# A change to a kernel

A Trainium2 kernel in raw Bass. Each change is traced through the code before it is run; then its result is given, and at the end why.

## The inputs

From the reference program:

~~~python
D_MODEL = 2048
BATCH = 1
SEQ = 256
DEPTH = 1
HEAD_DIM = 128
N_ATTN_HEADS = 8
ATTN_WIDTH = N_ATTN_HEADS * HEAD_DIM
CONV_CHANNELS = D_MODEL - ATTN_WIDTH
CONV_GROUPS = 8
MIX_WIDTH = ATTN_WIDTH + CONV_CHANNELS
IN_COLS = 3 * ATTN_WIDTH + 2 * CONV_CHANNELS
MOBA_BLOCK = 256
MOBA_TOPK = 3
Q_CHUNK = 64
CONV_WIDTH = 31
D_FF = 4 * D_MODEL
RMS_EPS = 1e-6
LN_EPS = 1e-5
DEPTH_2 = 2
GRID_W = 64
CTX_LEN = 256
HALF_DIM = HEAD_DIM // 2
AXIS_FREQS = HEAD_DIM // 4
ROPE_THETA = 10000.0
N_HEADS_A = 8
N_KV_A = 2
N_HEADS_B = 8
N_KV_B = 2
G_A = N_HEADS_A // N_KV_A
G_B = N_HEADS_B // N_KV_B
Q_BLOCK = 128
WINDOW = 128
BAND = Q_BLOCK + 2 * WINDOW
ATTN_SCALE = HEAD_DIM ** -0.5
NEG_INF = -1e30
Q_W = (N_HEADS_A + N_HEADS_B) * HEAD_DIM
KV_A_W = N_KV_A * HEAD_DIM
KV_B_W = N_KV_B * HEAD_DIM
KV_W = 2 * KV_A_W + 2 * KV_B_W
ATTN_WIDTH_2 = Q_W
EVEN_IN = Q_W + KV_W + ATTN_WIDTH_2
POOL_WIDTH = D_MODEL
POOL_SIZES = (2, 4, 8, 16)
N_POOL_GROUPS = len(POOL_SIZES)
EPS = 1e-6
def setup_inputs(seed=0):
    out = dict(first_inputs(seed))
    for name, value in second_inputs(seed + 1).items():
        if name != "x":
            out[name + "_2"] = value
    return out
def setup_inputs(seed=0):
    import zlib
    import numpy as np
    out = dict(_drawn_inputs(seed))
    spreads = {}
    factors = {'g_mix_pre': 2.945,
     'b_glu': 3.598,
     'ln_conv_g': 3.406,
     'ln_conv_b': 4.214,
     'g_mix_post': 3.649,
     'g_ffn_pre': 4.186,
     'g_ffn_post': 4.714,
     'ev_mod_b_2': 3.235,
     'ev_pre_g_2': 5.105,
     'ev_post_g_2': 22.478,
     'ev_q_norm_2': 8.0,
     'ev_k_norm_2': 8.0,
     'ev_sink_2': 8.0,
     'od_mod_b_2': 4.494,
     'od_pre_g_2': 4.745,
     'od_post_g_2': 23.053,
     'od_pool_scale_2': 3.255}
    for name, (base, spread) in spreads.items():
        noise = np.random.default_rng([zlib.crc32(name.encode()), seed]).standard_normal(out[name].shape)
        drawn = base * np.exp(spread * noise) if base else spread * noise
        out[name] = __import__('jax').numpy.asarray(drawn.astype(out[name].dtype))
    for name, factor in factors.items():
        out[name] = (out[name] * factor).astype(out[name].dtype)
    return out
~~~

## The kernel

This version passes the check below. Parts that the changes do not touch are left out, as marked.

~~~python
import math
from contextlib import ExitStack
import numpy as np
import concourse.bass as bass
import concourse.mybir as mybir
F32 = mybir.dt.float32
F32R = mybir.dt.float32r
ACT = mybir.ActivationFunctionType
ALU = mybir.AluOpType
AX = mybir.AxisListType
P = 128
T = 256
TT = T // P
D = 2048
KT = D // P
BW = 512
NBLK = D // BW
STEPS = 8
KPS = KT // STEPS
SLOTS = 4
FT = BW // P
HEADS = 8
HD = 128
CONV_TILES = 8
TAPS = 31
# ... lines 26 to 29 left out
POOL_PAD = 16
# ... lines 31 to 38 left out
BLOCK, ACC = {}, {}
_b = _a = 0
for _name, _nb, _na in PRODUCTS:
    BLOCK[_name], ACC[_name] = _b, _a
    _b, _a = _b + _nb, _a + _na
LAST_BLOCK = _b - 1
# ... lines 45 to 65 left out
COLS = [("g_mix_pre", 16), ("b_glu", 16), ("b_dw", 8), ("ln_g", 8), ("ln_b", 8), ("g_ffn_pre", 16),
        ("c", 16), ("c_ctx", 16), ("ev_mod_b", 48), ("ev_pre_g", 16), ("ev_post_g", 16),
        ("od_mod_b", 48), ("od_pre_g", 16), ("od_post_g", 16), ("pool_scale", 16), ("sink", 8),
        ("slope", 8), ("w_dw", CONV_TILES * TAPS)]
# ... lines 70 to 76 left out
R0, R1, R2, R3, SCRATCH = 0, 4096, 8192, 10240, 11264
HPAD = T + PAD
UPAD = T + 2 * POOL_PAD
def build_program(nc, io, out):
# ... lines 81 to 85 left out
    with ExitStack() as ctx:
        def sb(name, shape, dt=F32):
            return ctx.enter_context(nc.sbuf_tensor(name, shape, dt))
        def sem(name):
            return ctx.enter_context(nc.semaphore(name))
        raw = sb("raw", [P, 4, 4, BW])
        w_hi = sb("w_hi", [P, SLOTS, KPS, BW], F32R)
        w_lo = sb("w_lo", [P, SLOTS, KPS, BW], F32R)
# ... lines 94 to 96 left out
        a_hi, a_lo = a_pair[:, 0], a_pair[:, 1]
        b_hi = sb("b_hi", [P, KT, T], F32R)
        b_lo = sb("b_lo", [P, KT, T], F32R)
# ... lines 100 to 102 left out
        ones = sb("ones", [P, P])
# ... lines 104 to 114 left out
        sums = sb("sums", [P, 5, TT])
# ... lines 116 to 120 left out
        ln_rstd = sb("ln_rstd", [P, T])
        EV_GATE, EV_SHIFT, EV_SHIFT_C, EV_SCALE, EV_SCALE_C, OD_SHIFT, OD_SCALE, OD_GATE = range(8)
        banks = ctx.enter_context(nc.psum_tensor("banks", [P, 8, 512], F32))
        aux = banks[:, 4:8, :]
        two_banks = [banks[:, 2 * i:2 * i + 2, :].rearrange("p a n -> p (a n)") for i in range(4)]
        acc = two_banks[:2]
# ... lines 127 to 129 left out
        def outer_acc(g, bi):
            return two_banks[bi if g < FF_GROUPS - 1 or bi < 3 else 0]
        h_dram = nc.dram_tensor("h_spill", (T, D), F32, kind="Internal").ap()
        gate_dram = nc.dram_tensor("gate_rows", (2, D), F32, kind="Internal").ap()
        def view(off, *shape):
            n = math.prod(shape)
            v = scratch[:, off:off + n]
            if len(shape) == 2:
                v = v.rearrange("p (a b) -> p a b", a=shape[0])
            elif len(shape) == 3:
                v = v.rearrange("p (a b c) -> p a b c", a=shape[0], b=shape[1])
            return v
        Y = view(R0, TT, D)
        X = view(R1, TT, D)
        grow = view(R2, D)
        xy_junk = view(R3 + 512, 512).bitcast(mybir.dt.bfloat16).rearrange("p (t n) -> p t n", t=TT)
        junk = view(R3, 512).bitcast(mybir.dt.bfloat16).rearrange("p (t n) -> p t n", t=TT)
        qk_T = view(R0, 2 * HEADS, T)
        conv_in = view(R1, CONV_TILES, HPAD)
        v_tok1 = view(R1 + CONV_TILES * HPAD, TT, HEADS * HD)
        o = R1 + CONV_TILES * HPAD + TT * HEADS * HD
        sig = view(o, FT, T)
        prob1 = view(o, 2, 3 * P)
        rstd_b = ln_rstd[:].unsqueeze(1).to_broadcast([P, FT, T])
        token_diag = ln_rstd[:].rearrange("p (t n) -> p t n", t=TT)
        score1 = [aux[:, i, P:4 * P] for i in range(2)]
        seen = [slice(0, P), slice(P, 3 * P)]
        prob_T1 = view(o + 4 * T, 3 * P)
        out_acc = [acc[0][:, :], acc[1][:, :], aux[:, 0:2, :].rearrange("p a n -> p (a n)"), acc[1][:, :]]
        ln_mean = aux[:, 2, 0:T]
        ln_var = aux[:, 3, 0:T]
# ... lines 161 to 166 stand in the diff
        ff_sum = Y
        relu = view(R2, FT, T)
        hid = view(R2 + FT * T, FT, T)
        q_T = view(R0, 16, T)
        k_T = view(R1, 4, 512)
        v_tok2 = view(R1 + 2048, 4, 512)
        q_sb = [view(R2 + 1024 * i, 1024) for i in range(2)]
        kB_sb = view(R2 + 2048, 1024)
# ... lines 175 to 178 left out
        kv_acc = [(acc[0][:, :], aux_high), (acc[1][:, :], acc[0][:, :])]
        CTX_PAIRS = ((0, 1, 2, 3), (4, 5, 6, 7))
        prob2 = mod_sum[:, 1, :].rearrange("p (b t k) -> p b t k", b=2, t=TT)
        prob_T2 = view(R2, 4, T)
        q_stage2 = view(R2 + 1024, 2, T)
        v_stage2 = view(R2 + 1536, 4, HD)
        z_gate = view(R2 + 2048, FT, T)
        score2 = [aux[:, 0:2, :].rearrange("p a n -> p (a n)"), acc[1][:, :]]
        gated = view(R2, FT, T)
        mod_tmp = view(R2 + 2048, 4, T)
        silu_g = view(R0, KT, T)
        u_low = view(R0 + 1024, FT, T)
        u_pad = view(R2, FT, UPAD)
        win_a = view(R2 + FT * UPAD, FT, UPAD)
        win_b = mod_sum[:, 1, 0:FT * UPAD].rearrange("p (c t) -> p c t", c=FT)
        pooled = view(R0, FT, T)
# ... lines 195 to 204 left out
        split_done = sem("split_done")
        step_done = sem("step_done")
        acc_free = sem("acc_free")
# ... lines 208 to 219 left out
        tile_done = sem("tile_done")
# ... lines 221 to 225 left out
        dve_self = sem("dve_self")
# ... lines 227 to 234 left out
        rstd_row = sem("rstd_row")
        rstd_ready = sem("rstd_ready")
        a_ready = sem("a_ready")
        ones_ready = sem("ones_ready")
        u_low_out = sem("u_low_out")
        u_summed = sem("u_summed")
# ... lines 241 to 246 stand in the diff
        ln_act = sem("ln_act")
        conv_hi = sem("conv_hi")
        conv_ready = sem("conv_ready")
        heads_hi = sem("heads_hi")
        heads_ready = sem("heads_ready")
        q_staged = sem("q_staged")
# ... lines 253 to 266 left out
        y_squared = sem("y_squared")
# ... lines 268 to 276 left out
        hid_ready = sem("hid_ready")
# ... lines 278 to 291 left out
        p_ready = sem("p_ready")
# ... lines 293 to 304 left out
        def _(sp):
            def gate_to_rows(i):
                sp.wait_ge(gate_out, 16 * (i + 1))
                sp.dma_start(grow, gate_dram[i].partition_broadcast(P)).then_inc(grow_in, 16)
            def load_block(b, w, row_tile, column, quarters=range(4)):
                for q in quarters:
                    sp.wait_ge(split_done, 8 * b + 2 * q + 2)
                    sp.dma_start(raw[:, q], w[:, row_tile(4 * q), column]).then_inc(raw_in[q], 16)
            def rows(first=0):
                return lambda k: slice(first + k, first + k + 4)
            sp.dma_start(X[:, 0, :], io["x"][0:P, :]).then_inc(x_first[0], 16)
            for n in range(2):
                half = slice(D // 2 * n, D // 2 * (n + 1))
                sp.dma_start(X[:, 1, half], io["x"][P:2 * P, half]).then_inc(x_first[1 + n], 16)
# ... lines 319 to 323 left out
            for n, c0 in enumerate((4096, 3072, 4096 + BW, 3072 + BW)):
                load_block(BLOCK["u"] + n, W, rows(), slice(c0, c0 + BW), range(0 if n else 1, 4))
# ... lines 326 to 330 left out
            with sp.Fori(0, 2) as half:
                for part in range(3):
                    load_block(BLOCK["qkv"] + 3 * half + part, W, rows(), bass.ds(BW * half + 1024 * part, BW))
            W = weights["w_out"]
            for u, (column, quarter) in enumerate(OUT_UNITS):
                sp.wait_ge(split_done, 8 * BLOCK["out"] + (2 * u + 2 if u < 4 else 8 + UNIT_ENDS[u - 4]))
                sp.dma_start(raw[:, u % 4], W[:, 4 * quarter:4 * quarter + 4, BW * column:BW * (column + 1)]
                             ).then_inc(raw_in[u % 4], 16)
                if u == 8:
                    sp.wait_ge(heads_ready, 8)
                    sp.dma_start(grow, io["g_mix_post"].partition_broadcast(P)).then_inc(grow_in, 16)
                if u == 11:
                    sp.wait_ge(conv_ready, 8)
                    sp.dma_start(X, tok(io["x"])).then_inc(x_in, 16)
# ... lines 345 to 358 left out
            sp.wait_ge(hid_ready, 4 * FF_GROUPS)
            sp.dma_start(grow, io["g_ffn_post"].partition_broadcast(P)).then_inc(grow_in, 16)
# ... lines 361 to 366 left out
            for n in range(2):
# ... lines 368 to 370 left out
                sp.dma_start(tok(h_dram)[:, :, half], X[:, :, half]).then_inc(h_out, 16)
                sp.dma_start(Y[:, :, half], tok(io["ctx"])[:, :, half]).then_inc(x_in, 16)
# ... lines 373 to 385 left out
            sp.dma_start(X, tok(h_dram)).then_inc(x_in, 16)
# ... lines 387 to 397 left out
            sp.wait_ge(p_ready, 4)
# ... lines 399 to 402 left out
            for c in range(NBLK):
                part = slice(BW * c, BW * (c + 1))
                sp.wait_ge(h_ready[0], 3 * NBLK + c + 1)
                sp.dma_start(out[0:P, part], X[:, 0, part]).then_inc(out_done, 16)
            sp.wait_ge(out_done, 16 * TT * NBLK)
        @block.gpsimd
        def _(pool):
            nc.gpsimd.memset(ones[:], 1.0).then_inc(ones_ready, 1)
# ... lines 411 to 432 left out
            pool.wait_ge(split_done, 8 + 4)
# ... lines 434 to 462 left out
        def _(act):
# ... lines 464 to 476 left out
            def block_done(b):
                act.wait_ge(step_done, 4 + 8 * (b + 1))
# ... lines 479 to 482 left out
            def sums_of_squares(src, product, tiles=range(TT)):
                for tt in tiles:
                    nc.scalar.activation(product[:, tt, :], src[:, tt, :], ACT.Square, accum_out=norm_s[:, tt:tt + 1]).then_inc(ssq_ready, 1)
# ... lines 486 to 498 left out
            def norm_scaled(m, scale, hi, pairs):
                for j in pairs:
                    act.wait_ge(tr_done, KT // 2 * m + j + 1)
                    for k in (2 * j, 2 * j + 1):
                        nc.scalar.activation(hi[:, k, :], norm_bank(m, k), ACT.Copy, scale=scale[:, k:k + 1]).then_inc(norm_hi, 1)
            def first_column(m, scale, shift, hi):
# ... lines 505 to 510 left out
                nc.scalar.activation(hi[:, 1, :], mod_tmp[:, 1, :], ACT.Copy).then_inc(pair_tmp, 1)
            def pair_modulated(m, scale, shift, hi, pairs):
                for j in pairs:
# ... lines 514 to 522 left out
                    if j % 2 == 0:
                        act.wait_ge(norm_tmp, NORM_TMP0[m] + j)
                        nc.scalar.activation(hi[:, 2 * j:2 * j + 2, :], mod_tmp[:, 2 * j % 4:2 * j % 4 + 2, :], ACT.Copy).then_inc(norm_hi, 2)
            def ctx_pair(j):
# ... lines 527 to 532 left out
                nc.scalar.activation(b_hi[:, 2 * j:2 * j + 2, :], mod_tmp[:, 2 * j % 4:2 * j % 4 + 2, :], ACT.Copy).then_inc(norm_hi, 2)
            def row_block(name, i, par, tiles=range(TT), tiles_done=0):
                act.wait_ge(acc_free, 2 + ACC[name] + i)
                for tt in tiles:
                    if tiles_done and tt == 0:
                        act.wait_ge(tile_done, tiles_done)
# ... lines 539 to 587 left out
            def qkv_read(n):
                half, part = n // 3, n % 3
                block_done(QKV + n)
                a2 = acc[n % 2][:, :]
# ... lines 592 to 610 left out
            def head_read1(h):
# ... lines 612 to 616 left out
                nc.scalar.activation(b_hi[:, h, :], head_o[:, h % 2, :], ACT.Copy).then_inc(heads_hi, 1)
# ... lines 618 to 649 left out
            nc.scalar.activation(conv_sq, conv_y, ACT.Square).then_inc(conv_sq_ready, 1)
            ahead1([34, 35])
            act.wait_ge(ln_act, 1)
            nc.scalar.activation(ln_rstd[:], ln_rstd[:], ACT.Sqrt).then_inc(conv_sq_ready, 1)
            ahead1([36])
            act.wait_ge(ln_act, 2)
            for k in range(CONV_TILES + 1):
                if k < CONV_TILES:
                    nc.scalar.activation(conv_sq[:, k, :], conv_y[:, k, :], ACT.Silu, bias=col("ln_b", k),
                                         scale=col("ln_g", k)).then_inc(conv_sq_ready, 1)
                if k:
                    act.wait_ge(conv_sq_ready, 2 + k)
                    nc.scalar.activation(b_hi[:, HEADS + k - 1, :], conv_sq[:, k - 1, :], ACT.Copy).then_inc(conv_hi, 1)
                if k in (1, 3, 6):
                    ahead1([{1: 37, 3: 38, 6: 39}[k]])
            def out_block(i):
                act.wait_ge(acc_free, 2 + ACC["out"] + i)
                for tt in range(TT):
                    if i == 3 and tt == 0:
                        act.wait_ge(tile_done, 1)
# ... lines 670 to 695 left out
            nc.scalar.activation(ln_rstd[:], aux[:, 0, 0:T], ACT.Copy).then_inc(rstd_ready, 1)
            def ff_hidden(g):
                for bi in range(4):
# ... lines 699 to 704 left out
                    if n:
                        act.wait_ge(hid_ready, n)
                    nc.scalar.activation(hid, wide_low[bi % 2], ACT.Copy).then_inc(low_out, 1)
# ... lines 708 to 710 left out
                    nc.scalar.activation(b_hi[:, 4 * bi:4 * bi + FT, :], relu, ACT.Square).then_inc(hid_hi, 1)
# ... lines 712 to 761 left out
            def q_block(b, par, n):
                block_done(b)
                nc.scalar.activation(q_sb[n % 2], acc[par][:, :], ACT.Copy).then_inc(acc_free, 1)
            def head_squares(src, m):
# ... lines 766 to 768 left out
                nc.scalar.activation(rope_t[0], src, ACT.Square).then_inc(q_sq, 1)
# ... lines 770 to 772 left out
            def q_out(n):
                act.wait_ge(q_tr, n + 1)
                src = acc[1][:, :].rearrange("p (a n) -> p a n", a=2) if n == 5 else aux[:, 0:2, :]
# ... lines 776 to 839 left out
            def z_silu(i):
# ... lines 841 to 843 left out
                nc.scalar.activation(z_gate, acc[0][:, :].rearrange("p (f t) -> p f t", f=FT), ACT.Silu).then_inc(acc_free, 1)
            def z_round(i):
                act.wait_ge(z_mul, i + 1)
                nc.scalar.activation(b_hi[:, span(4 * i, FT), :], q_T[:, span(4 * i, FT), :], ACT.Copy).then_inc(z_hi, 1)
# ... lines 848 to 917 left out
            def u_round(g):
                act.wait_ge(u_pooled, g + 1)
                nc.scalar.activation(b_hi[:, FT * g:FT * (g + 1), :], pooled, ACT.Copy).then_inc(u_hi, 1)
# ... lines 921 to 951 left out
            for g in range(4):
# ... lines 953 to 956 left out
                nc.scalar.activation(a_hi[:, FT * g:FT * (g + 1), :], gated, ACT.Copy).then_inc(p_hi, 1)
# ... lines 958 to 969 left out
            for c in range(NBLK):
                part = slice(BW * c, BW * (c + 1))
                act.wait_ge(h_ready[1], 3 * NBLK + c + 1)
                nc.scalar.dma_start(out[P:2 * P, part], X[:, 1, part]).then_inc(out_done, 16)
        @block.vector
        def _(dve):
            chain = [0]
            def link(ins):
                chain[0] += 1
                ins.then_inc(dve_self, 1)
                dve.wait_ge(dve_self, chain[0])
            def split_lo(b, steps):
                for s in steps:
                    dve.wait_ge(hi_ready, 8 * b + s + 1)
                    nc.vector.tensor_tensor(w_lo[:, s % SLOTS], raw[:, s // 2, KPS * (s % 2):KPS * (s % 2) + KPS, :],
                                            w_hi[:, s % SLOTS].bitcast(F32), ALU.subtract).then_inc(split_done, 1)
# ... lines 986 to 1001 left out
            def block_done(b):
                dve.wait_ge(step_done, 4 + 8 * (b + 1))
# ... lines 1004 to 1022 left out
            def turn_parts(unit, v, part, sums_before, temp, first, count):
                n = TURN_END[unit] - 4 * (MOD_VECTORS[unit] - v)
                for i in range(first, first + count):
# ... lines 1026 to 1034 left out
                    else:
                        nc.vector.tensor_reduce(mod_part[:, part, MH // 32 * half:MH // 32 * (half + 1)],
                                                temp[half].rearrange("p (b j) -> p b j", j=32), AX.X, ALU.add).then_inc(mod_turned, 1)
# ... lines 1038 to 1055 left out
            def norm_scaled(m, scale, hi, lo, pairs):
                for j in pairs:
                    for k in (2 * j, 2 * j + 1):
                        dve.wait_ge(norm_hi, KT * m + (k + 1 if j == 0 else 2 * j + 2))
                        nc.vector.scalar_tensor_tensor(lo[:, k, :], norm_bank(m, k), scale[:, k:k + 1],
                                                       hi[:, k, :].bitcast(F32), ALU.mult, ALU.subtract).then_inc(a_ready, 1)
# ... lines 1062 to 1075 left out
            def first_pair(m, scale, shift, hi, lo):
# ... lines 1077 to 1080 left out
                for k in range(2):
                    if k == 1:
                        dve.wait_ge(pair_tmp, m)
                    nc.vector.tensor_tensor(lo[:, k, :], mod_tmp[:, k, :], hi[:, k, :].bitcast(F32), ALU.subtract).then_inc(a_ready, 1)
# ... lines 1085 to 1108 left out
            def ctx_low(j):
                dve.wait_ge(norm_hi, KT * 3 + 2 * j + 2)
                nc.vector.tensor_tensor(b_lo[:, 2 * j:2 * j + 2, :], mod_tmp[:, 2 * j % 4:2 * j % 4 + 2, :],
                                        b_hi[:, 2 * j:2 * j + 2, :].bitcast(F32), ALU.subtract).then_inc(a_ready, 2)
            dve.sem_inc(split_done, 8)
# ... lines 1114 to 1139 left out
            link(nc.vector.memset(conv_in[:, :, 0:PAD], 0.0))
            tap_now = [0]
            def conv_taps(n):
                for o in range(tap_now[0], min(tap_now[0] + n, CONV_TILES * TAPS)):
                    pair, t, c = o // (2 * TAPS), o % (2 * TAPS) // 2, o % 2
                    ct = 2 * pair + c
                    src, y, w = conv_in[:, ct, t:t + T], conv_y[:, ct, :], col("w_dw", TAPS * ct + t)
                    if t == 0:
                        e = nc.vector.tensor_scalar(y, src, w, col("b_dw", ct), ALU.mult, ALU.add)
                    else:
                        dve.wait_ge(conv_tap, o - 1)
                        e = nc.vector.scalar_tensor_tensor(y, src, w, y, ALU.mult, ALU.add)
                    e.then_inc(conv_tap, 1)
                tap_now[0] += n
            for i in range(2):
# ... lines 1155 to 1171 left out
                link(nc.vector.tensor_tensor(glu, wide_high[1], glu, ALU.add))
# ... lines 1173 to 1178 left out
            def ahead1(f):
                if not 24 <= f < 56:
                    split_lo(QKV + 3 + f // STEPS, [f % STEPS])
# ... lines 1182 to 1184 left out
                nc.vector.tensor_tensor(w_lo[:, f % SLOTS], raw[:, unit % 4, KPS * half:KPS * half + KPS, :],
                                        w_hi[:, f % SLOTS].bitcast(F32), ALU.subtract).then_inc(split_done, 1)
            def softmax1(m):
# ... lines 1188 to 1192 left out
                for tt in range(TT):
                    e = nc.vector.tensor_reduce(soft[:, p, tt:tt + 1], s[:, seen[tt]], AX.X, ALU.max)
# ... lines 1195 to 1197 left out
            def head_low1(h):
                dve.wait_ge(heads_hi, h + 1)
                nc.vector.tensor_tensor(b_lo[:, h, :], head_o[:, h % 2, :], b_hi[:, h, :].bitcast(F32),
                                        ALU.subtract).then_inc(heads_ready, 1)
            def head_slot1(m):
# ... lines 1203 to 1215 left out
                        if k == 2 and m >= 2:
                            head_low1(m - 2)
                else:
                    head_low1(m - 2)
                    if m < 7:
                        conv_taps((CONV_TILES * TAPS - tap_now[0]) // (7 - m))
            softmax1(0)
# ... lines 1223 to 1229 stand in the diff
            dve.wait_ge(ln_centre, 1)
            nc.vector.tensor_tensor(conv_y, conv_y, ln_rstd[:].unsqueeze(1).to_broadcast([P, CONV_TILES, T]),
                                    ALU.subtract).then_inc(ln_centre, 1)
            ahead1(32)
# ... lines 1234 to 1239 stand in the diff
            ahead1(34)
            dve.wait_ge(conv_sq_ready, 2)
            link(nc.vector.reciprocal(ln_rstd[:], ln_rstd[:]))
            nc.vector.tensor_tensor(conv_y, conv_y, ln_rstd[:].unsqueeze(1).to_broadcast([P, CONV_TILES, T]),
                                    ALU.mult).then_inc(ln_act, 1)
            ahead1(35)
            ahead1(36)
            for k in range(CONV_TILES):
                dve.wait_ge(conv_hi, k + 1)
                nc.vector.tensor_tensor(b_lo[:, HEADS + k, :], conv_sq[:, k, :], b_hi[:, HEADS + k, :].bitcast(F32),
# ... lines 1250 to 1253 left out
            def gained(squares, i, source, each_tile=None, tiles=range(TT)):
                for tt in tiles:
                    dve.wait_ge(y_squared, squares + tt + 1)
                    e = nc.vector.tensor_tensor(Y[:, tt, span(BW * i, BW)], source[:, BW * tt:BW * (tt + 1)],
                                                grow[:, span(BW * i, BW)], ALU.mult)
                    if each_tile:
                        e.then_inc(each_tile, 1)
                if not each_tile:
                    if TT - 1 in tiles:
                        e.then_inc(acc_free, 1)
                    else:
                        link(e)
            dve.wait_ge(grow_in, 16)
            for i in range(3):
# ... lines 1268 to 1271 left out
                gained(2 * i, i, out_acc[i])
# ... lines 1273 to 1276 left out
            def post_sums():
                link(nc.vector.tensor_reduce(norm_s[:, 0:2], ssq_part[:, :, 0:NBLK - 1], AX.X, ALU.add))
                nc.vector.tensor_scalar(post_base[:], norm_s[:, 0:2], 1.0 / D, RMS_EPS, ALU.mult, ALU.add).then_inc(var_ready, 1)
            def post_scale(name, tt):
                dve.wait_ge(std_ready, STD[name] + tt)
                link(nc.vector.reciprocal(resid_s[:, tt:tt + 1], norm_s[:, 4 + tt:5 + tt]))
            def add_to_residual(columns, tiles=range(TT), before=1):
                for c in columns:
                    for tt in tiles:
                        part = slice(BW * c, BW * (c + 1))
                        nc.vector.scalar_tensor_tensor(X[:, tt, part], y_part(before, tt, c), resid_s[:, tt:tt + 1], X[:, tt, part],
                                                       ALU.mult, ALU.add).then_inc(h_ready[tt], 1)
            def head_residual(second, tt):
                part = slice(T * second, T * (second + 1))
                e = nc.vector.scalar_tensor_tensor(X[:, tt, part], Y[:, tt, part], resid_s[:, tt:tt + 1], X[:, tt, part],
# ... lines 1292 to 1294 left out
            def gained_products(i, tiles=range(TT), before=1):
                for tt in tiles:
# ... lines 1297 to 1300 left out
                    nc.vector.scalar_tensor_tensor(xy_junk[:, tt, :], y_part(before, tt, i), 2.0, X[:, tt, part], ALU.mult, ALU.mult,
                                                   accum_out=xy_part[:, tt, i:i + 1]).then_inc(xy_done, 1)
            def products_before(squares):
                dve.wait_ge(yy_done, squares)
                dve.wait_ge(xy_done, squares)
                nc.vector.tensor_reduce(sums[:, 1, :], yy_part[:, :, 0:NBLK - 1], AX.X, ALU.add)
                link(nc.vector.tensor_reduce(sums[:, 2, :], xy_part[:, :, 0:NBLK - 1], AX.X, ALU.add))
            def residual_square(name, tt, squares):
# ... lines 1309 to 1312 left out
                link(nc.vector.tensor_scalar(norm_s[:, 2 + tt:3 + tt], xy_part[:, tt, NBLK - 1:NBLK], sums[:, 2, tt:tt + 1], None, ALU.add))
                dve.wait_ge(yy_done, squares)
                link(nc.vector.tensor_scalar(norm_s[:, tt:tt + 1], yy_part[:, tt, NBLK - 1:NBLK], sums[:, 1, tt:tt + 1], r,
                                             ALU.add, ALU.mult))
                nc.vector.tensor_scalar(sums[:, 3, tt:tt + 1], norm_s[:, tt:tt + 1], norm_s[:, 2 + tt:3 + tt], r,
                                        ALU.add, ALU.mult).then_inc(var_ready, 1)
            def residual_squares(name, squares, meanwhile):
# ... lines 1320 to 1322 left out
                link(nc.vector.tensor_tensor(norm_s[:, 2:4], xy_part[:, :, NBLK - 1], sums[:, 2, :], ALU.add))
                meanwhile()
                dve.wait_ge(yy_done, squares)
                for tt in range(TT):
                    e = nc.vector.tensor_scalar(norm_s[:, tt:tt + 1], yy_part[:, tt, NBLK - 1:NBLK], sums[:, 1, tt:tt + 1],
                                                resid_s[:, tt:tt + 1], ALU.add, ALU.mult)
                link(e)
# ... lines 1330 to 1370 left out
            def spread(p, start, end, total, hidden=1, outer=1):
                weight = lambda places: sum(hidden if q // 8 % 8 < 4 else outer for q in places)
                done = lambda q: total * weight(range(start, q)) // weight(range(start, end))
# ... lines 1374 to 1408 left out
            def hidden_low(n):
                bi = n % 4
                dve.wait_ge(hid_hi, n + 1)
                nc.vector.tensor_tensor(b_lo[:, FT * bi:FT * (bi + 1), :], hid,
                                        b_hi[:, FT * bi:FT * (bi + 1), :].bitcast(F32), ALU.subtract).then_inc(hid_ready, 1)
# ... lines 1414 to 1426 left out
            def ff_hidden(g):
                for bi in range(4):
# ... lines 1429 to 1431 left out
                    nc.vector.tensor_tensor(relu, wide_high[bi % 2], hid, ALU.add).then_inc(acc_free, 1)
                    if n == 0:
                        dve.wait_ge(rstd_ready, 1)
                    dve.wait_ge(acc_free, 2 + ACC["ff"] + 8 * g + bi + 1)
                    nc.vector.scalar_tensor_tensor(relu, relu, 0.0, rstd_b, ALU.max, ALU.mult).then_inc(relu_ready, 1)
            def ff_add(g, bi):
                block_done(BLOCK["ff"] + 8 * g + 4 + bi)
                s = ff_sum[:, :, BW * bi:BW * (bi + 1)]
                product = outer_acc(g, bi).rearrange("p (t n) -> p t n", t=TT)
                if g == 0:
                    nc.vector.tensor_copy(s, product).then_inc(acc_free, 1)
                else:
                    dve.wait_ge(acc_free, 2 + ACC["ff"] + 8 * g)
                    nc.vector.tensor_tensor(s, s, product, ALU.add).then_inc(acc_free, 1)
# ... lines 1446 to 1449 left out
            def last_add(n, tiles=range(TT)):
                for tt in tiles:
                    if n == NBLK - 1 and tt == 0:
                        dve.wait_ge(tile_done, 2)
# ... lines 1454 to 1458 left out
            def ff_gained(n, tiles=range(TT)):
                for tt in tiles:
# ... lines 1461 to 1465 left out
                    nc.vector.tensor_tensor(y_part(0, tt, n), part, grow[:, BW * n:BW * (n + 1)], ALU.mult).then_inc(gained_tile, 1)
# ... lines 1467 to 1504 left out
            def rope(src, heads, temps=rope_t):
# ... lines 1506 to 1514 left out
                nc.vector.tensor_tensor(src, t1, t2, ALU.add).then_inc(q_roped, 1)
# ... lines 1516 to 1559 left out
            def z_split(i):
                dve.wait_ge(z_hi, i + 1)
                nc.vector.tensor_tensor(b_lo[:, span(4 * i, FT), :], q_T[:, span(4 * i, FT), :],
                                        b_hi[:, span(4 * i, FT), :].bitcast(F32), ALU.subtract).then_inc(z_ready, 1)
            def head_slots(i, windowed, first=False):
                for j in range(4):
# ... lines 1566 to 1573 left out
                    nc.vector.tensor_reduce(soft[:, p, 0:2], s3, AX.X, ALU.max).then_inc(head_max, 1)
# ... lines 1575 to 1655 left out
            def pool_windows(g):
                size = POOL_SIZES[g]
                bufs = (win_a, win_b)
                def add(level):
                    w, out_of = 2 ** (level + 1), 8 - 2 ** level
                    lo, hi = POOL_PAD - out_of, POOL_PAD + T + out_of
                    src = bufs[(level + 1) % 2] if level else u_pad
                    if level == 0:
                        e = nc.vector.tensor_tensor(bufs[0][:, :, lo:hi], src[:, :, lo - 1:hi - 1], src[:, :, lo:hi], ALU.add)
                    else:
                        e = nc.vector.tensor_tensor(bufs[level % 2][:, :, lo:hi], src[:, :, lo - w // 4:hi - w // 4],
                                                    src[:, :, lo + w // 4:hi + w // 4], ALU.add)
                    link(e)
                def part(m):
# ... lines 1670 to 1678 left out
                    if m == 2:
                        mean = bufs[(levels - 1) % 2][:, :, POOL_PAD:POOL_PAD + T]
                        link(nc.vector.tensor_tensor(mean, mean, inv_cnt[:, g, :].unsqueeze(1).to_broadcast([P, FT, T]), ALU.mult))
                        nc.vector.tensor_tensor(pooled, mean, u_pad[:, :, POOL_PAD:POOL_PAD + T], ALU.subtract).then_inc(u_pooled, 1)
                    if m == 3:
                        dve.wait_ge(u_hi, g + 1)
                        nc.vector.tensor_tensor(b_lo[:, FT * g:FT * (g + 1), :], pooled, b_hi[:, FT * g:FT * (g + 1), :].bitcast(F32),
# ... lines 1686 to 1692 left out
            for n in range(8):
                windows = pool_windows(n - 1) if 1 <= n <= 4 else None
                def beside(m):
# ... lines 1696 to 1702 left out
                if n == 0:
                    for m in range(4):
                        split_lo(BLOCK["odu"] + 1, [m])
                        beside(m)
                else:
                    run_ahead(BLOCK["odu"] + n, beside)
            b = BLOCK["pool"]
            for g in range(4):
# ... lines 1711 to 1719 left out
                if g:
                    dve.wait_ge(p_ready, g)
                for f in range(FT):
                    e = nc.vector.scalar_tensor_tensor(gated[:, f, :], acc[g % 2][:, T * f:T * (f + 1)],
# ... lines 1724 to 1726 left out
                nc.vector.tensor_tensor(a_lo[:, FT * g:FT * (g + 1), :], gated, a_hi[:, FT * g:FT * (g + 1), :].bitcast(F32),
                                        ALU.subtract).then_inc(p_ready, 1)
            for n in range(4):
                b = BLOCK["odo"] + n
                split_lo(b, range(4, 8))
                if b < LAST_BLOCK:
                    split_lo(b + 1, range(4))
                if n == 0:
                    dve.wait_ge(grow_in, 64)
                if n < NBLK - 1:
# ... lines 1737 to 1751 stand in the diff
                first = s == 0 if first is None else first
                for t in range(KPS):
                    k = KPS * s + t
                    if tile_ready:
                        tile_ready(t)
                    for f in range(FT):
                        o = a2[:, T * f:T * (f + 1)]
                        wh = w_hi[:, s % SLOTS, t, P * f:P * (f + 1)]
                        wl = w_lo[:, s % SLOTS, t, P * f:P * (f + 1)]
                        nc.tensor.matmul(o, wh, hi[:, k, :], start=first and t == 0 and f % 2 == 0, stop=False, skip_group_check=True)
                        nc.tensor.matmul(o, wh, lo[:, k, :], start=False, stop=False, skip_group_check=True)
                        last = nc.tensor.matmul(o, wl, hi[:, k, :], start=False, stop=t == KPS - 1, skip_group_check=True)
                return last
            def wide_step(b, s, rows, out, tile_ready=None):
                def both(t):
                    for f in range(FT):
                        e = nc.tensor.matmul(out[:, f, :], w_hi[:, s % SLOTS, t, P * f:P * (f + 1)], rows[:, :, KPS * s + t, :],
                                             start=s == 0 and t == 0, stop=False, skip_group_check=True)
                    return e
                def low(t):
                    for f in range(FT):
                        e = nc.tensor.matmul(out[:, f, T:2 * T], w_lo[:, s % SLOTS, t, P * f:P * (f + 1)], rows[:, 0, KPS * s + t, :],
                                             start=False, stop=s == STEPS - 1 and t == KPS - 1, skip_group_check=True)
                    return e
                if s % 2:
# ... lines 1777 to 1780 left out
                    for t in range(KPS):
                        last = both(t)
                else:
# ... lines 1784 to 1787 left out
                    for t in range(KPS):
                        last = low(t)
                return last
            def wide_product(b, a, region, beside=None):
                pe.wait_ge(acc_free, a + 1)
                for s in range(STEPS):
                    pe.wait_ge(split_done, 8 * b + s + 9)
                    wide_step(b, s, a_pair, wide_acc[region]).then_inc(step_done, 1)
                    if beside:
                        beside(s)
            def step_tokens(b, s, a2, hi, lo, slot=None, tile_ready=None):
                slot = s % SLOTS if slot is None else slot
                for t in range(KPS):
                    k = KPS * s + t
                    if tile_ready:
                        tile_ready(t)
                    for tt in range(TT):
                        o = a2[:, BW * tt:BW * (tt + 1)]
                        ah = hi[:, k, P * tt:P * (tt + 1)]
                        nc.tensor.matmul(o, ah, w_hi[:, slot, t, :], start=s == 0 and t == 0, stop=False, skip_group_check=True)
                        nc.tensor.matmul(o, ah, w_lo[:, slot, t, :], start=False, stop=False, skip_group_check=True)
# ... lines 1809 to 1817 stand in the diff
                            ah = hi[:, k, P * tt:P * (tt + 1)]
                            nc.tensor.matmul(o, ah, w_hi[:, slot, t, :], start=False, stop=False, skip_group_check=True)
                            nc.tensor.matmul(o, ah, w_lo[:, slot, t, :], start=False, stop=False, skip_group_check=True)
                            e = nc.tensor.matmul(o, lo[:, k, P * tt:P * (tt + 1)], w_hi[:, slot, t, :], skip_group_check=True,
                                                 start=False, stop=s == STEPS - 1 and t == KPS - 1)
                        if tt == TT - 1:
# ... lines 1824 to 1837 stand in the diff
                    pe.wait_ge(split_done, 8 * b + s + 9)
                    form(b, s, out, hi, lo).then_inc(step_done, 1)
                    if beside:
                        beside(s)
            def transposes(m, src, groups=range(KT // 2)):
                for j in groups:
                    if m == 3:
# ... lines 1845 to 1850 left out
                    for tt in range(TT):
# ... lines 1852 to 1857 left out
                        for k in range(2):
                            o = norm_bank(m, 2 * j + k)[:, P * tt:P * (tt + 1)]
                            tile = src[:, tt, P * (2 * j + k):P * (2 * j + k + 1)]
# ... lines 1861 to 1865 left out
            def keep_warm(count):
                for _ in range(count):
                    nc.tensor.matmul(aux[:, 2, 0:P], ones[:], ones[:], start=True, stop=True)
            def norm_product(m, b, a, form, lead):
                keep_warm(WARM[m])
                transposes(m, X, range(lead))
                pe.wait_ge(acc_free, a + 1)
                for s in range(STEPS):
                    def tile_ready(t):
                        pe.wait_ge(a_ready, KT * m + KPS * s + t + 1)
                    pe.wait_ge(split_done, 8 * b + s + 9)
                    (wide_step(b, s, a_pair, wide_acc[0], tile_ready) if form is wide_step
                     else form(b, s, acc[0][:, :], a_hi, a_lo, tile_ready=tile_ready)).then_inc(step_done, 1)
                    transposes(m, X, range(s + lead if s == 0 else s + 3, min(s + 4, KT // 2)))
                    if m == 0 and s == STEPS - 1:
                        pe.wait_ge(ident_in, 16)
                    if m == 1 and s == 5:
                        pe.wait_ge(scale_ready, 2 * TT)
                        for tt in range(TT):
                            e = nc.tensor.matmul(aux[:, 0, P * tt:P * (tt + 1)], ones[:], token_diag[:, tt, :], start=True, stop=True)
# ... lines 1886 to 1897 left out
            pe.sem_inc(step_done, SLOTS)
# ... lines 1899 to 1904 left out
            def qkv_step(n, s):
# ... lines 1906 to 1908 left out
                pe.wait_ge(split_done, 8 * b + s + 9)
                form = step_feature if n % 3 < 2 else step_tokens
                form(b, s, acc[n % 2][:, :], a_hi, a_lo).then_inc(step_done, 1)
# ... lines 1912 to 1919 left out
            for n in range(3):
                for s in range(STEPS):
# ... lines 1922 to 1924 left out
            def out_step(n):
                unit, half = OUT_STEPS[n]
                column, quarter = OUT_UNITS[unit]
                s = 2 * quarter + half
                pe.wait_ge(heads_ready if s < 4 else conv_ready, KPS * (s % 4) + KPS)
                if s == 0:
                    if column == 2:
                        pe.wait_ge(exp_done, HEADS)
                    else:
                        pe.wait_ge(acc_free, ACC["out"] + (1, 2, 3, 4)[column])
                pe.wait_ge(split_done, 8 * BLOCK["out"] + n + 9)
                step_tokens(BLOCK["out"], s, out_acc[column], b_hi, b_lo, n % SLOTS).then_inc(step_done, 1)
# ... lines 1937 to 1952 left out
            def head_slot1(m):
# ... lines 1954 to 1956 left out
                    scores1(m + 1)
                if m < 4:
                    for k in range(3):
                        qkv_step(3 + (6 * m + k) // STEPS, (6 * m + k) % STEPS)
                else:
                    out_step(m - 4)
                if m >= 1:
# ... lines 1964 to 1973 stand in the diff
            probs1(HEADS - 1)
            out_step(5)
            weigh_v1(HEADS - 1)
# ... lines 1977 to 1988 stand in the diff
            norm_product(1, BLOCK["ff"], ACC["ff"], wide_step, 2)
            pe.wait_ge(rstd_ready, 1)
            def ff_hidden(g, first):
                for bi in range(first, 4):
                    wide_product(BLOCK["ff"] + 8 * g + bi, ACC["ff"] + 8 * g + bi, bi % 2)
# ... lines 1994 to 2000 stand in the diff
            ff_outer(0, 0)
            def first_hidden(g, unit, vectors, u):
                def beside(s):
                    if s == 3:
                        pe.wait_ge(acc_free, 2 + ACC["ff"] + 8 * g)
                        sum_mod(unit, vectors, u)
                wide_product(BLOCK["ff"] + 8 * g, ACC["ff"] + 8 * g, 0, beside)
# ... lines 2008 to 2017 left out
            def q_transposes(n, tiles):
# ... lines 2019 to 2021 left out
                src = q_sb[n % 2] if n < 5 else kB_sb
                for x, (dst, s) in enumerate(tiles):
                    o = acc[1][:, P * dst:P * (dst + 1)] if n == 5 else aux[:, dst // 4, P * (dst % 4):P * (dst % 4 + 1)]
                    e = nc.tensor.transpose(o, src[:, P * s:P * (s + 1)], ident[:])
# ... lines 2026 to 2028 left out
            for n in range(4):
                def ctx_beside(s):
                    if n < 3 and s in (1, 3, 5, 6):
                        transposes(3, Y, [CTX_PAIRS[n - 1][(s + 1) // 2 - 1 if s < 6 else 3]])
                if n:
                    product(BLOCK["evq"] + n, ACC["evq"] + n, acc[n % 2], step_tokens, a_hi, a_lo, beside=ctx_beside)
                    q_transposes(n - 1, q_tiles)
                else:
                    norm_product(2, BLOCK["evq"], ACC["evq"], step_tokens, 2)
            pe.wait_ge(a_ready, 4 * KT)
            for m in range(2):
# ... lines 2040 to 2042 left out
                for s in range(STEPS):
                    pe.wait_ge(split_done, 8 * b + s + 9)
                    step_tokens(b, s, x_acc, a_hi, a_lo)
                    if m == 1 and s == 0:
                        pe.wait_ge(acc_free, 2 + ACC["evkv"] + 1)
                    step_tokens(b, s, ctx_acc, b_hi, b_lo).then_inc(step_done, 1)
# ... lines 2049 to 2069 left out
            def z_step(i, s):
                pe.wait_ge(split_done, 8 * (Z + i) + s + 9)
                step_feature(Z + i, s, acc[0][:, :], a_hi, a_lo).then_inc(step_done, 1)
# ... lines 2073 to 2098 left out
            with pe.Fori(1, 4) as i:
                head_slots(i)
            prob_transposes(15, 3, 0)
            def last_head(s):
                if s == 0:
                    prob_transposes(15, 3, 1, 0)
                if s == 1:
# ... lines 2106 to 2112 stand in the diff
            norm_product(4, BLOCK["odu"], ACC["odu"], wide_step, 2)
            for g in range(1, 4):
                wide_product(BLOCK["odu"] + g, ACC["odu"] + g, g % 2)
            with pe.Fori(0, 2) as i:
                for par in range(2):
                    wide_product(BLOCK["odg"] + 2 * i + par, ACC["odg"] + 2 * i + par, par)
            b = BLOCK["pool"]
            for g in range(4):
                pe.wait_ge(acc_free, ACC["pool"] + g + 1)
                pe.wait_ge(u_ready, g + 1)
                for x in range(2):
                    s = 2 * g + x
                    pe.wait_ge(split_done, 8 * b + s + 9)
                    step_feature(b, s, acc[g % 2][:, :], b_hi, b_lo, first=x == 0).then_inc(step_done, 1)
                if g == 1:
# ... lines 2128 to 2134 stand in the diff
    dist = np.where(d >= 0, -d, -1e32).astype(np.float32)
    band = np.where(np.abs(d) <= WINDOW, 0.0, -1e30).astype(np.float32)
    freqs = HD // 4
    inv = (np.float32(10000.0) ** (-np.arange(freqs, dtype=np.float32) / np.float32(freqs))).astype(np.float32)
    row = (pos // GRID_W).astype(np.float32)
    column = (pos % GRID_W).astype(np.float32)
    ang = np.concatenate([row[:, None] * inv, column[:, None] * inv], axis=-1).astype(np.float32)
# ... lines 2142 to 2154 left out
def kernel(**inputs):
# ... lines 2156 to 2161 left out
    packed = {
# ... lines 2163 to 2168 left out
        "w_dw": a["w_dw"].reshape(TAPS, CONV_TILES, P).transpose(2, 1, 0).reshape(P, CONV_TILES * TAPS),
# ... lines 2170 to 2188 left out
~~~

## The check

Each version is built for the chip and then run in the instruction-level simulator with its race detector on. The run must end, and the outputs must be finite and agree with the reference within bounds. A version can fail by a data race, a semaphore race, a deadlock, NaN or inf, wrong values, a read of memory that it has not written, or a refusal by the build. The simulator fills memory that was never written with NaN and refuses most reads of bytes that still belong to an earlier tile.

## Change 1, to the kernel above

~~~diff
--- before.py
+++ after.py
@@ -161,6 +161,7 @@
         head_o = table[:, 512:1024].rearrange("p (b t) -> p b t", b=2)
         conv_y = mod_sum[:, 1, :].rearrange("p (c t) -> p c t", c=CONV_TILES)
         conv_sq = view(R1, CONV_TILES, T)
+        conv_half = view(R1, CONV_TILES // 2, T)
         last_gained = mod_sum[:, 1, 0:BW]
         def y_part(before, tt, c):
             return last_gained if before == 0 and (tt, c) == (TT - 1, NBLK - 1) else Y[:, tt, span(BW * c, BW)]
@@ -241,6 +242,7 @@
         sig_ready = sem("sig_ready")
         conv_tap = sem("conv_tap")
         conv_total = sem("conv_total")
+        square_total = sem("square_total")
         conv_sq_ready = sem("conv_sq_ready")
         ln_sum = sem("ln_sum")
         ln_centre = sem("ln_centre")
@@ -1223,7 +1225,11 @@
             for m in range(HEADS):
                 head_slot1(m)
             dve.wait_ge(conv_tap, CONV_TILES * TAPS)
-            nc.vector.tensor_reduce(ln_rstd[:], conv_y.rearrange("p c t -> p t c"), AX.X, ALU.add).then_inc(conv_total, 1)
+            def channels_added(src, done):
+                link(nc.vector.tensor_tensor(conv_half, src[:, 0:4, :], src[:, 4:8, :], ALU.add))
+                link(nc.vector.tensor_tensor(conv_half[:, 0:2, :], conv_half[:, 0:2, :], conv_half[:, 2:4, :], ALU.add))
+                nc.vector.tensor_tensor(ln_rstd[:], conv_half[:, 0, :], conv_half[:, 1, :], ALU.add).then_inc(done, 1)
+            channels_added(conv_y, conv_total)
             ahead1(31)
             dve.wait_ge(ln_sum, 1)
             nc.vector.tensor_scalar(ln_rstd[:], ln_mean, 1.0 / 1024, None, ALU.mult).then_inc(ln_centre, 1)
@@ -1234,6 +1240,8 @@
             head_low1(HEADS - 2)
             ahead1(33)
             head_low1(HEADS - 1)
+            dve.wait_ge(conv_sq_ready, 1)
+            channels_added(conv_sq, square_total)
             halves("ev_gate", 8, 2)
             dve.wait_ge(ln_sum, 2)
             nc.vector.tensor_scalar(ln_rstd[:], ln_var, 1.0 / 1024, LN_EPS, ALU.mult, ALU.add).then_inc(ln_act, 1)
@@ -1737,15 +1745,23 @@
                     gained(2 * (2 * NBLK + n), n, acc[n % 2])
             dve.wait_ge(y_squared, TT * (3 * NBLK - 1))
             post_sums()
-            gained(2 * (3 * NBLK - 1), NBLK - 1, acc[1], None, [0])
+            def last_gains(tt):
+                if tt == 0:
+                    dve.wait_ge(tile_done, 4)
+                else:
+                    block_done(LAST_BLOCK)
+                e = nc.vector.tensor_tensor(Y[:, tt, BW * 3:BW * 4], acc[1][:, BW * tt:BW * (tt + 1)], grow[:, BW * 3:BW * 4], ALU.mult)
+                if tt == TT - 1:
+                    e.then_inc(acc_free, 1)
+                else:
+                    link(e)
+            last_gains(0)
             post_scale("odo", 0)
-            add_to_residual(range(3), [0])
-            gained(2 * (3 * NBLK - 1), NBLK - 1, acc[1], None, [1])
+            add_to_residual(range(NBLK), [0])
+            last_gains(1)
             dve.wait_ge(acc_free, 2 + ACC["odo"] + 4)
             post_scale("odo", 1)
-            add_to_residual([0], [1])
-            add_to_residual([3], [0])
-            add_to_residual(range(1, NBLK), [1])
+            add_to_residual(range(NBLK), [1])
         @block.tensor
         def _(pe):
             def step_feature(b, s, a2, hi, lo, first=None, tile_ready=None):
@@ -1809,9 +1825,11 @@
                         last = nc.tensor.matmul(o, lo[:, k, P * tt:P * (tt + 1)], w_hi[:, slot, t, :], skip_group_check=True,
                                                 start=False, stop=s == STEPS - 1 and t == KPS - 1)
                 return last
-            def last_steps(steps, a2, hi, lo):
+            def last_steps(steps, a2, hi, lo, splits=None):
                 for tt in range(TT):
                     for s, slot in steps:
+                        if splits is not None and tt == 0:
+                            pe.wait_ge(split_done, splits + s)
                         for t in range(KPS):
                             k = KPS * s + t
                             o = a2[:, BW * tt:BW * (tt + 1)]
@@ -1824,14 +1842,13 @@
                             e.then_inc(step_done, 1)
                     if tt < TT - 1:
                         e.then_inc(tile_done, 1)
-            def product(b, a, out, form, hi, lo, ready=None, per=1, base=0, beside=None, by_tile=False):
+            def product(b, a, out, form, hi, lo, ready=None, per=1, base=0, beside=None, by_tile=0):
                 pe.wait_ge(acc_free, a + 1)
                 for s in range(STEPS):
-                    if by_tile and s == STEPS - 2:
+                    if by_tile and s == STEPS - by_tile:
                         if ready is not None:
                             pe.wait_ge(ready, base + (KPS * STEPS - 1) // per + 1)
-                        pe.wait_ge(split_done, 8 * b + STEPS + 8)
-                        last_steps([(s, s % SLOTS), (s + 1, (s + 1) % SLOTS)], out, hi, lo)
+                        last_steps([(x, x % SLOTS) for x in range(s, STEPS)], out, hi, lo, 8 * b + 9)
                         break
                     if ready is not None:
                         pe.wait_ge(ready, base + (KPS * s + KPS - 1) // per + 1)
@@ -1964,10 +1981,6 @@
                     weigh_v1(m - 1)
                 for k in range(3, 6) if m < 4 else ():
                     qkv_step(3 + (6 * m + k) // STEPS, (6 * m + k) % STEPS)
-            def channel_sums(sums, rows):
-                for k in range(CONV_TILES):
-                    e = nc.tensor.matmul(sums, ones[:], rows[:, k, :], start=k == 0, stop=k == CONV_TILES - 1)
-                e.then_inc(ln_sum, 1)
             for m in range(HEADS):
                 head_slot1(m)
             out_step(4)
@@ -1977,12 +1990,12 @@
             pe.wait_ge(prob_T_ready, HEADS)
             pe.wait_ge(conv_total, 1)
             nc.tensor.matmul(ln_mean, ones[:], ln_rstd[:], start=True, stop=True).then_inc(ln_sum, 1)
-            out_step(6)
-            out_step(7)
-            pe.wait_ge(conv_sq_ready, 1)
+            for n in range(6, 9):
+                out_step(n)
+            pe.wait_ge(square_total, 1)
             pe.wait_ge(head_copied, HEADS)
-            channel_sums(ln_var, conv_sq)
-            for n in range(8, 30):
+            nc.tensor.matmul(ln_var, ones[:], ln_rstd[:], start=True, stop=True).then_inc(ln_sum, 1)
+            for n in range(9, 30):
                 out_step(n)
             pe.wait_ge(split_done, 8 * BLOCK["out"] + 31 + 9)
             last_steps([(6, 30 % SLOTS), (7, 31 % SLOTS)], out_acc[3], b_hi, b_lo)
@@ -1994,7 +2007,7 @@
             def ff_outer(g, base, last=False):
                 for bi in range(4):
                     product(BLOCK["ff"] + 8 * g + 4 + bi, ACC["ff"] + 8 * g + 4 + bi, outer_acc(FF_GROUPS - 1 if last else 0, bi),
-                            step_tokens, b_hi, b_lo, hid_ready, FT, base, by_tile=last and bi == 3)
+                            step_tokens, b_hi, b_lo, hid_ready, FT, base, by_tile=2 * (last and bi == 3))
                     if last and bi == 2:
                         sum_mod("ev_scale", 2, 2)
             ff_hidden(0, 1)
@@ -2106,7 +2119,7 @@
                     weigh_v(15, 3)
             for n in range(4):
                 product(BLOCK["evo"] + n, ACC["evo"] + n, acc[(n + 1) % 2], step_tokens, b_hi, b_lo, z_ready, FT, 0,
-                        beside=None if n else last_head, by_tile=n == 3)
+                        beside=None if n else last_head, by_tile=2 * (n == 3))
                 if n == 1:
                     sum_mod("od_scale", 2, 3)
             pe.wait_ge(mod_cols_ready, 4)
@@ -2128,7 +2141,7 @@
                     pe.wait_ge(acc_free, 2 + ACC["pool"])
                     sum_mod("od_gate", 1, 4)
             for n in range(4):
-                product(BLOCK["odo"] + n, ACC["odo"] + n, acc[n % 2], step_tokens, a_hi, a_lo, p_ready, FT, 0, by_tile=n == 3)
+                product(BLOCK["odo"] + n, ACC["odo"] + n, acc[n % 2], step_tokens, a_hi, a_lo, p_ready, FT, 0, by_tile=4 * (n == 3))
 def shape_constants():
     pos = np.arange(T)
     d = pos[:, None] - pos[None, :]
~~~

### Trace

1. Hunks, in order.
 - (a) `conv_half` is a new name on scratch R1, [P,4,T], aliasing the first half of `conv_sq`.
 - (b) New semaphore `square_total`.
 - (c) The DVE channel sum of `conv_y` becomes three adds, ending in `ln_rstd` and `conv_total`.
 - (d) DVE waits `conv_sq_ready` 1, adds `conv_sq` over channels into `ln_rstd`, and increments `square_total`.
 - (e) The tail of DVE uses `last_gains` in place of `gained`, with the residual order regrouped; it touches `acc[1]` (banks 2 and 3), Y, grow, `tile_done`, `step_done` and `acc_free`.
 - (f) `last_steps` gets per-step `split_done` waits, and `by_tile` becomes a count.
 - (g) PE `channel_sums` is removed, `out_step(8)` moves ahead of the variance product, and one matmul makes `ln_var`.
 - (h) `by_tile` values: 2 for ff and evo, 4 for odo.

2. Space for (a). R1 = 4096 and `conv_half` takes 1024 elements, 4096 to 5119. `qk_T` is 16*256 = 4096 elements from 0, so it ends at 4095. `grow` starts at 8192. The bytes belonged to `conv_in`; its readers are the taps, and `dve.wait_ge(conv_tap, CONV_TILES * TAPS)`, 248, stands before the first add. That closes the overwrite.

3. First `channels_added(conv_y, conv_total)`. Add one: channels 0..3 plus 4..7, all 8 covered. Add two: 0..1 plus 2..3 in place, output equal to its first input. Add three: 0 plus 1 into `ln_rstd`. Is each read-after-write on DVE guarded? `link` increments `dve_self` and waits `chain[0]` after adds one and two. The third increments `conv_total`; PE waits it. The operands are fp32 in SBUF with full partitions, hence same start quadrant.

4. Can ACT's Square write `conv_sq` over `conv_half` while add three reads it? Add three completes, then `conv_total`, PE `ln_sum` 1, DVE `dve.wait_ge(ln_sum, 1)`, then `ln_centre` 1 and 2. The subtract of the mean must precede squaring. ACT's wait for it is in left-out lines, but that need existed before the change. The chain covers the new buffer as well.

5. Second call. `conv_half` equals `conv_sq[:, 0:4]`, so add one writes exactly over its in0 while in1 is channels 4..7: element by element, with no shifted overlap. Its writer, ACT Square, increments `conv_sq_ready` to 1, and DVE now waits for that. Later `conv_sq_ready` counts (Sqrt makes 2) come after `ln_act` 1, which DVE gives only after `ln_sum` 2, so the value is unambiguous. Silu's overwrite of `conv_sq` waits `ln_act` 2, after these adds.

6. `ln_rstd` reuse. Readers before the second write: the mean matmul, closed by `ln_sum` 1, and the subtract, closed by `ln_centre` 2 through the Square to `conv_sq_ready` 1. After it: PE waits `square_total` 1, the matmul gives `ln_sum` 2, then DVE rewrites `ln_rstd` after `dve.wait_ge(ln_sum, 2)`. `ln_sum` still totals 2. The ones matmul sums 128 partitions of the channel sum, so the value equals the previous eight-matmul sum up to rounding.

7. Does the new order in (g) deadlock? Out step n uses split f = 24+n. Step 8 needs f = 32, and DVE issues `ahead1(32)` before the new wait. Steps 6 and 7 need f = 30 and 31, both before it. ACT needs f up to 33 before the Square (34 is printed after it); f = 33 reuses the slot of step 5, which PE runs before. The left-out `OUT_UNITS` settles whether step 8 wants `heads_ready` or `conv_ready`. SP prints a `heads_ready` 8 wait at unit 8 and a `conv_ready` one at unit 11, and step 8 is unit 5, so a head quarter is indicated. `heads_ready` 8 comes from `head_low1(HEADS - 1)`, before DVE's new wait. No cycle shows.

8. Step 8 now also precedes `pe.wait_ge(head_copied, HEADS)`. If it is column 2 at s = 0 it opens banks 4 and 5, and `out_step` itself then waits `exp_done` 8 for the scores. `head_copied` stands directly before `ln_var`, bank 7. The place of the head outputs is left out; nothing printed puts them in banks 4 or 5. This remains a small risk.

9. (f) for ff and evo: `splits` = 8b+9. At tt = 0, s = 6 waits 8b+15 and s = 7 waits 8b+16, the latter equal to the old single wait 8b+16. For out, `splits` is None and the outer wait remains. For odo: steps 4..7 in slots 0..3, waits 8b+13 to 8b+16. All four slots stay held through tt = 1, with `step_done` given there, four times. Is something waiting for a slot? `if b < LAST_BLOCK` stops the next block's splits, and odo+3 is the last block. Steps 0..3 freed slots 0..3 for 4..7. `p_ready` needs (16-1)//4+1 = 4, and DVE gives 4. No hang.

10. `start` for step 4 is False, so banks 2 and 3 keep accumulating steps 0..3. Tile 0 is bank 2 and tile 1 is bank 3, so reading tile 0 beside PE's tile 1 touches different banks.

11. (e), `tile_done`: the out, ff, evo and odo products each add one, so 4 means the odo tile 0. Tile 1 waits `block_done(LAST_BLOCK)`, all steps. `acc_free` gets its one increment at tt = 1, as `gained` gave, and `dve.wait_ge(acc_free, 2 + ACC["odo"] + 4)` follows before residual reads. Tile 0 uses `link`. `h_ready` counts rise in columns 0..3 for both tiles, matching the `3 * NBLK + c + 1` waits of both output queues.

12. What did `gained` wait for that `last_gains` does not? `dve.wait_ge(y_squared, squares + tt + 1)`, with squares = 22: 23 for tile 0, 24 for tile 1. `last_gains(0)` waits only `tile_done` 4, and the earlier DVE wait is `TT * (3 * NBLK - 1)` = 22. ACT's `row_block` waits `tile_done` too at tt 0 and then makes the squares of that same accumulator tile (its body is partly left out). The same PE completion thus releases ACT's read of bank 2 and DVE's read of bank 2, all 128 partitions.

13. Does anything order them? `post_scale("odo", 0)` waits `std_ready`, but after the DVE read is issued. Tile 1 repeats it on bank 3: `step_done` releases DVE, and ACT squares the same bank. No edge in either direction. The Trainium skill's PSUM page says ScalarE read with VectorE read on one bank and quadrant raises `PSUM_COLLISION` and returns wrong data, reads against reads included. The bytes are only read, so an ordinary write race is absent; the fault is the bank conflict.

14. Weighing. The LayerNorm rework and the per-step waits close. The first fault met is the unordered ACT and DVE access to bank 2 at the last product. The reservations are that the ACT square lines are left out and that a checker might look only at writes. Forecast: the race detector reports a PSUM bank conflict between the square of the last odo tile and `last_gains`.

Verdict before the run: it fails with a data race (chance of passing: 36 in 100).

### Result

The version failed with a data race.

~~~text
PsumBankConflict: PSUM bank conflict (core 0): Activation READ(banks) and the earlier DVE READ(banks) both use PSUM bank 2, partitions 0-31, and nothing orders them: the earlier instruction is DVE instruction #1680 and engine Activation is only synchronized with DVE instructions through #1677.
Prior Instruction I-7215 : DVE TensorTensor wait:S[tile_done]>=4 out=[dt.float32@scratch_set+1536:[[11264, 128], [1, 512]]] in=[dt.float32@banks_set+1024:[[4096, 128], [1, 512]], dt.float32@scratch_set+9728:[[11264, 128], [1, 512]]] op=AluOpType.mult  update:S[dve_self]++1
Current Instruction I-3616 : ACT Activation wait:S[tile_done]>=4 out=[dt.bfloat16@scratch_set+20480:[[22528, 128], [1, 512]], dt.float32@ssq_part_set+3:[[8, 128], [1, 1]]] in=[dt.float32@banks_set+1024:[[4096, 128], [1, 512]], 0, 1, 0] func=ActivationFunctionType.Square  update:S[y_squared]++1
~~~

## Trying a fix

Steps 12 and 13 found it. DVE #1680, the tile 0 product of `last_gains` into Y at 1536, and the Activation Square both wait only `tile_done` 4 and read bank 2. Tile 1 repeats this on bank 3. Both need the `y_squared` wait that `gained` made, 23 and 24.

~~~diff
--- before.py
+++ after.py
@@ -1751,4 +1751,5 @@
                 else:
                     block_done(LAST_BLOCK)
+                dve.wait_ge(y_squared, TT * (3 * NBLK - 1) + tt + 1)
                 e = nc.vector.tensor_tensor(Y[:, tt, BW * 3:BW * 4], acc[1][:, BW * tt:BW * (tt + 1)], grow[:, BW * 3:BW * 4], ALU.mult)
                 if tt == TT - 1:
~~~

With counts 23 and 24, each DVE product starts after the Square of its tile, so neither bank is read by both engines. The version before the change made the same waits at the same points, so a deadlock is unlikely. The regrouped residual adds follow `link` for tile 0 and the `acc_free` wait for tile 1. What remains is a fault hidden near the output or a wrong value from the reworked LayerNorm sums. Chance of passing: 92 in 100.

The patched version passed the check.

The run confirms that the `y_squared` waits end the race; the patched version was not run on a chip. The patch cures the fault and gives up the overlap of Square and gain. The forecast's "neither bank is read by both engines" is false: both still read it, the gain after the Square. Bank 3 in the cause rests on left-out Activation lines, and no run tested that wait alone.

## Why change 1 failed

The deciding rule is on the Trainium skill's PSUM page: two engines on one bank and quadrant at once collide, reads against reads included. There a chip raises `PSUM_COLLISION`, and colliding readers mostly get wrong data, so a chip would be harmed wherever the reads overlap in time. Before the change, `dve.wait_ge(y_squared, squares + tt + 1)` in `gained` put each gain after its Square.

The trace in hindsight. The forecast was right. Steps 12 and 13 decided it, and both hold for tile 0. Step 12 took Activation's wait and Square partly from left-out lines; the message confirms both for tile 0. Step 13's bank 3 claim rests on left-out lines and was not run alone. Steps 4, 7 and 8 also leaned on left-out lines: the wait before the conv Square, `OUT_UNITS`, and the place of the head outputs. The patched version keeps the channel sums, the earlier `out_step(8)` and the four-step `by_tile`, so the check raises no objection to them; that says nothing about a chip.

To carry over. When a wait is dropped or replaced, check whether it also ordered the access after another engine's access to the same PSUM bank and quadrant. Reads by two engines of one bank and quadrant, with nothing to order them, conflict even though neither writes the bank.
